# A change to a kernel

A Trainium2 kernel in Tile. Each change is traced through the code before it is run; then its result is given, and at the end why.

## The inputs

From the reference program:

~~~python
D_MODEL = 1024
BATCH = 1
SEQ = 2048
DEPTH = 1
CHUNK = 64
Q_BLOCK = 128
N_MEM = 256
EPS = 1e-6
FOX_HEADS = 8
FOX_HEAD_DIM = 64
FOX_WIDTH = FOX_HEADS * FOX_HEAD_DIM
GDN_HEADS = 4
GDN_HEAD_DIM = 128
GDN_WIDTH = GDN_HEADS * GDN_HEAD_DIM
CONV_K = 4
MEM_HEADS = 4
MEM_HEAD_DIM = 128
MEM_WIDTH = MEM_HEADS * MEM_HEAD_DIM
N_BRANCH = 3
BRANCH_WIDTH = 512
IN_SIZES = (FOX_WIDTH, FOX_WIDTH, FOX_WIDTH, FOX_HEADS, FOX_WIDTH,
            GDN_WIDTH, GDN_WIDTH, GDN_WIDTH, GDN_HEADS, GDN_HEADS, GDN_WIDTH,
            MEM_WIDTH, MEM_WIDTH,
            N_BRANCH * D_MODEL)
N_IN = sum(IN_SIZES)
kernel_name = 'hybrid_fox_gdn_memory_gated_merge'
_drawn_inputs = setup_inputs
def setup_inputs(seed: int = 0) -> dict:
    key = jax.random.key(seed)
    ks = jax.random.split(key, 16)
    f32 = jnp.float32
    x = jax.random.normal(ks[0], (BATCH, SEQ, D_MODEL), f32)
    mem = jax.random.normal(ks[1], (BATCH, N_MEM, D_MODEL), f32)
    norm_g = 1.0 + 0.02 * jax.random.normal(ks[2], (DEPTH, D_MODEL), f32)
    w_in = jax.random.normal(ks[3], (DEPTH, D_MODEL, N_IN), f32) * (D_MODEL ** -0.5)
    b_fg = 1.0 + 3.0 * jax.random.uniform(ks[4], (DEPTH, FOX_HEADS), f32)
    b_merge = 0.02 * jax.random.normal(ks[5], (DEPTH, N_BRANCH * D_MODEL), f32)
    conv_w = jax.random.normal(ks[6], (DEPTH, CONV_K, 3 * GDN_WIDTH), f32) * (CONV_K ** -0.5)
    a_log = jnp.log(jax.random.uniform(ks[7], (DEPTH, GDN_HEADS), f32, 1.0, 16.0))
    dt0 = jnp.exp(jax.random.uniform(ks[8], (DEPTH, GDN_HEADS), f32,
                                     float(np.log(1e-3)), float(np.log(1e-1))))
    dt_bias = dt0 + jnp.log(-jnp.expm1(-dt0))
    gdn_norm_g = 1.0 + 0.02 * jax.random.normal(ks[9], (DEPTH, GDN_HEAD_DIM), f32)
    mem_norm_g = 1.0 + 0.02 * jax.random.normal(ks[10], (DEPTH, D_MODEL), f32)
    w_mem_kv = jax.random.normal(ks[11], (DEPTH, D_MODEL, 2 * MEM_WIDTH), f32) * (D_MODEL ** -0.5)
    w_branch = jax.random.normal(ks[12], (DEPTH, N_BRANCH, BRANCH_WIDTH, D_MODEL), f32) * (BRANCH_WIDTH ** -0.5)
    w_out = jax.random.normal(ks[13], (DEPTH, D_MODEL, D_MODEL), f32) * (0.5 * D_MODEL ** -0.5)
    final_norm_g = 1.0 + 0.02 * jax.random.normal(ks[14], (D_MODEL,), f32)
    return {'x': x, 'mem': mem, 'norm_g': norm_g, 'w_in': w_in, 'b_fg': b_fg,
            'b_merge': b_merge, 'conv_w': conv_w, 'a_log': a_log, 'dt_bias': dt_bias,
            'gdn_norm_g': gdn_norm_g, 'mem_norm_g': mem_norm_g, 'w_mem_kv': w_mem_kv,
            'w_branch': w_branch, 'w_out': w_out, 'final_norm_g': final_norm_g}
def setup_inputs(seed=0):
    import zlib
    import numpy as np
    out = dict(_drawn_inputs(seed))
    spreads = {}
    factors = {'mem': 3.612,
     'norm_g': 8.0,
     'b_merge': 21.69,
     'gdn_norm_g': 64.0,
     'mem_norm_g': 8.0,
     'w_mem_kv': 3.419,
     'final_norm_g': 8.257}
    for name, (base, spread) in spreads.items():
        noise = np.random.default_rng([zlib.crc32(name.encode()), seed]).standard_normal(out[name].shape)
        drawn = base * np.exp(spread * noise) if base else spread * noise
        out[name] = __import__('jax').numpy.asarray(drawn.astype(out[name].dtype))
    for name, factor in factors.items():
        out[name] = (out[name] * factor).astype(out[name].dtype)
    return out
~~~

## The kernel

This version passes the check below. Parts that the changes do not touch are left out, as marked.

~~~python
import collections
import heapq
from contextlib import ExitStack
import concourse.bass as bass
import concourse.tile as tile
from concourse import mybir
from concourse.masks import make_identity
from concourse._compat import with_exitstack
F32 = mybir.dt.float32
F32R = mybir.dt.float32r
BF16 = mybir.dt.bfloat16
AF = mybir.ActivationFunctionType
ALU = mybir.AluOpType
AX = mybir.AxisListType
PSUM = bass.MemoryType.PSUM
DRAM = bass.MemoryType.DRAM
P = 128
EPS = 1e-6
INF = float("inf")
class Plan:
    LAT = 0.35
# ... lines 22 to 30 left out
    def at(self, t, fn):
        self.n += 1
        heapq.heappush(self.events, (t, self.n, fn))
    def op(self, eng, dur, after=0.0):
        start = max(self.t[eng], after)
        self.t[eng] = start + dur
        return start + dur + self.LAT
    def act(self, n, after=0.0):
        return self.op("act", 0.2 + 0.00083 * n, after)
    def dve(self, n, after=0.0):
        return self.op("dve", 0.08 + 0.00104 * n, after)
    def pool(self, n, after=0.0):
        return self.op("pool", 0.1 + 0.0022 * n, after)
    def dma(self, kb=0.0, after=0.0):
# ... lines 45 to 48 left out
    def add(self, gen):
        part = [gen, None]
        try:
            part[1] = next(gen)
        except StopIteration:
            return
        self.parts.append(part)
    def run(self, last):
        last = [last, next(last)]
        def when(part):
            w = part[1][0]
            return w() if callable(w) else w
        while self.parts or last or self.events:
# ... lines 62 to 75 left out
            except StopIteration:
                if part is last:
                    last = None
                else:
                    self.parts.remove(part)
class Feed:
    def __init__(self, pl, n):
        self.pl, self.left, self.asked = pl, n, collections.deque()
    def ask(self, load, use):
        self.asked.append((load, use))
        self.pump()
    def pump(self):
        while self.asked and self.left:
            load, use = self.asked.popleft()
            self.left -= 1
            tile, t = load()
            self.pl.at(t, lambda: self.landed(use, tile))
    def landed(self, use, tile):
        use(tile)
        self.left += 1
        self.pump()
class Stores:
    def __init__(self, pl):
        self.pl, self.q = pl, collections.deque()
    def ask(self, t, fn, tile=True):
        self.q.append((fn, tile))
        self.pl.at(t, lambda: self.go(fn))
    def go(self, fn):
        while any(f is fn for f, _ in self.q):
            self.q.popleft()[0]()
    def leave(self, n):
        while sum(tile for _, tile in self.q) > n:
            self.q.popleft()[0]()
class Ring:
    def __init__(self, pool, tag, n):
        self.pool, self.tag, self.free, self.i = pool, tag, [0.0] * n, 0
    def when(self):
        return self.free[self.i % len(self.free)]
    def take(self, name):
        k = self.i % len(self.free)
        self.i += 1
        self.free[k] = INF
        t = self.pool.tile([P, 512], F32, tag=self.tag, name=name, bufs=len(self.free))
        return t, k
    def done(self, k, t):
        self.free[k] = t
def later(*ws):
    return lambda: max(w() if callable(w) else w for w in ws)
# ... lines 124 to 126 left out
def tile_trunk(ctx, tc, x, mem, norm_g, w_in, w_lg, b_fg, b_mg, conv_w, a_log, dt_b,
               gdn_g, mem_g, w_kv, w_br, w_out, final_g, out):
    nc = tc.nc
    S, D = x.shape
    NM = mem.shape[0]
    KT = D // P
    NG = S // 512
    NCH = S // P
    CPS = min(8, NCH)
    NSET = NCH // CPS
    pl = Plan()
    const = ctx.enter_context(tc.tile_pool(name="const", bufs=1))
    dram = ctx.enter_context(tc.tile_pool(name="dram", bufs=1, space=DRAM))
# ... lines 140 to 143 left out
    ident = const.tile([P, P], F32, name="ident")
# ... lines 145 to 152 left out
    def move(dst, src, kb=0.0, after=0.0):
        nc.sync.dma_start(dst, src)
        return pl.dma(kb, after)
    def load_consts():
        move(gn_col, gdn_g)
        move(bmg, b_mg)
        nc.vector.tensor_scalar(bmg, bmg, 0.5, None, ALU.mult)
        move(cw, conv_w)
    Gt = const.tile([P, NCH, 4], F32, name="Gt")
    Bt = const.tile([P, NCH, 4], F32, name="Bt")
    WQ = const.tile([P, NCH, 4], F32, name="WQ")
    EGL = const.tile([P, NCH, 4], F32, name="EGL")
    dq = [dram.tile([P, 4, 512], F32, name=f"dq{g}") for g in range(NG)]
    dk = [dram.tile([P, 4, 512], F32, name=f"dk{g}") for g in range(NG)]
    dv = [dram.tile([P, 4, 512], F32, name=f"dv{g}") for g in range(NG)]
    dza = [dram.tile([P, 4, 512], F32, name=f"dza{g}") for g in range(NG)]
    dzb = [dram.tile([P, 4, 512], F32, name=f"dzb{g}") for g in range(NG)]
    dzm = [dram.tile([P, 4, 512], F32, name=f"dzm{g}") for g in range(NG)]
    dgq = [dram.tile([P, 4, 12, P], F32, name=f"dgq{g}") for g in range(NG)]
    dgt = [dram.tile([P, 24, 512], F32, name=f"dgt{g}") for g in range(NG)]
    dya = [dram.tile([P, 4, 512], F32, name=f"dya{g}") for g in range(NG)]
    dyb = [dram.tile([P, 4, 512], F32, name=f"dyb{g}") for g in range(NG)]
    dym = [dram.tile([P, 4, 512], F32, name=f"dym{g}") for g in range(NG)]
    dpt = [[dram.tile([P, 8, 512], F32, name=f"dpt{n}_{g}") for g in range(NG)] for n in range(3)]
    dF = dram.tile([2, 8, S], F32, name="dF")
    dG = [dram.tile([4, 512], F32, name=f"dG{g}") for g in range(NG)]
    dkq = [dram.tile([P, 8, P], F32, name=f"dkq{c}") for c in range(NCH)]
    dau = [dram.tile([P, 4, 2, P], F32, name=f"dau{c}") for c in range(NCH)]
# ... lines 181 to 187 stand in the diff
        r = pool.tile([P, n], F32, tag=tag + "r", name=tag + "r")
        nc.vector.reciprocal(r, s)
        t = pool.tile([P, n], F32, tag=tag + "t", name=tag + "t")
        nc.vector.tensor_mul(t, r, r)
        nc.vector.tensor_mul(t, t, src)
        nc.vector.tensor_scalar(t, t, -0.5, 1.5, ALU.mult, ALU.add)
        nc.vector.tensor_mul(dst, r, t)
        return pl.op("dve", 0.4, pl.op("act", 1.5, after))
    HA = list(range((NG + 1) // 2))
    HB = list(range((NG + 1) // 2, NG))
    sA, sB, sW = ExitStack(), ExitStack(), ExitStack()
    wp = sW.enter_context(tc.tile_pool(name="wp", bufs=2, side="right"))
    hpB = sB.enter_context(tc.tile_pool(name="hpB", bufs=1, side="right"))
    hpA = sA.enter_context(tc.tile_pool(name="hpA", bufs=1, side="right"))
    hh = [(hpA if g in HA else hpB).tile([P, KT, 512], F32R, name=f"hh{g}") for g in range(NG)]
    hl = [(hpA if g in HA else hpB).tile([P, KT, 512], F32R, name=f"hl{g}") for g in range(NG)]
    ps1 = ExitStack()
    psw = ps1.enter_context(tc.tile_pool(name="psw", bufs=3, space=PSUM))
    rg, rc = Ring(psw, "g", 3), Ring(psw, "c", 3)
    hready = [INF] * NG
    hhalf = [INF] * 2
    state = {"gates_a": False, "fox": False, "pv": 0}
    done = {}
    def load_x(pool, src, row, bufs):
        xt = pool.tile([P, D], F32, tag="xt", name="xt", bufs=bufs)
        return xt, move(xt, src[row: row + P, :], 512)
    def rms_transposed(pool, load, ntile, g_bc, hi, lo, col0, ring, batch, on_dve=(), parts=1):
        tend = 0.0
        for t0 in range(0, ntile, batch):
# ... lines 217 to 219 left out
            for t in range(t0, t0 + batch):
                xt, td = load(t)
                acc = ss[:, t - t0:t - t0 + 1]
# ... lines 223 to 237 left out
            rs = pool.tile([P, batch], F32, tag="rs", name="rs")
            t1 = rsqrt(pool, rs, ss, batch, "p0", t1)
            for t in range(t0, t0 + batch):
                xt = xts[t - t0]
                nc.vector.scalar_tensor_tensor(xt, xt, rs[:, t - t0:t - t0 + 1], g_bc, ALU.mult, ALU.mult)
                t2 = pl.dve(D, t1)
                for hf in range(KT // 4):
                    yield later(t2, ring.when), 0.44
                    pt, kb = ring.take("ptx")
                    pt = four(pt)
# ... lines 248 to 250 left out
                    sl = (slice(None), slice(hf * 4, hf * 4 + 4), slice(col0 + t * P, col0 + (t + 1) * P))
# ... lines 252 to 257 left out
    def load_w(src, nm, eng_lo=None):
        kt = src.shape[1]
        cell = []
        def load():
            raw = wp.tile([P, kt, P], F32, tag="wraw", name=f"wr_{nm}")
            return raw, move(raw, src, kt * 64)
        def use(raw):
# ... lines 265 to 288 left out
    def ev_copy(dst, i, eng="dve"):
        def f(g, ps):
            t = ev_tile("evc")
            if eng == "dve":
                nc.vector.tensor_copy(t, ps)
                e = pl.dve(512, pl.pe)
            else:
                nc.scalar.copy(t, ps)
                e = pl.act(512, pl.pe)
            outs.ask(e, lambda: move(dst[g][:, i, :], t, 256))
            return e
        return f
    def ev_silu2(dst, i):
        def f(g, ps):
            t = ev_tile("evt")
            nc.scalar.activation(t, ps, AF.Tanh, scale=0.5)
            nc.vector.scalar_tensor_tensor(t, t, 1.0, ps, ALU.add, ALU.mult)
            e = pl.dve(512, pl.act(512, pl.pe))
            outs.ask(e, lambda: move(dst[g][:, i, :], t, 256))
            return e
        return f
    def ev_gate(i):
        def f(g, ps):
            t = ev_tile("evg")
            nc.scalar.activation(t, ps, AF.Tanh, bias=bmg[:, i:i + 1], scale=0.5)
            e = pl.act(512, pl.pe)
            outs.ask(e, lambda: move(dgt[g][:, i, :], t, 256))
            return e
        return f
# ... lines 318 to 324 stand in the diff
                nc.vector.tensor_copy(xb[:, 0:3], prev[0][:, 512:515])
            prev[0] = xb
            nc.scalar.copy(xb[:, 3:515], ps)
            e = pl.act(512, pl.pe)
            t = ev_tile("evv")
            nc.vector.tensor_scalar(t, xb[:, 3:515], cw[:, wi, 3:4], None, ALU.mult)
            for j in range(3):
                nc.vector.scalar_tensor_tensor(t, xb[:, j:j + 512], cw[:, wi, j:j + 1], t, ALU.mult, ALU.add)
            nc.scalar.activation(t, t, AF.Silu)
            outs.ask(pl.act(512, pl.op("dve", 3.3, e)),
                     lambda: move(dgq[g][:, :, i, :], t.rearrange("p (c n) -> p c n", c=4), 256))
            return e
        return f
    def ev_silu(dst, i):
        def f(g, ps):
# ... lines 340 to 342 left out
            outs.ask(e, lambda: move(dst[g][:, i, :], t, 256))
            return e
        return f
    def part_norm():
        with tc.tile_pool(name="p0", bufs=2) as p0:
# ... lines 348 to 352 left out
            move(g_bc, norm_g.partition_broadcast(P), 512)
            first = [load_w(w_in[0], "in0")]
            x0 += [load_x(p0, x, t * P, 6) for t in (2, 3)]
            first.append(load_w(w_in[1], "in1"))
            load_consts()
            state["first"] = first
# ... lines 359 to 365 left out
    def part_logits():
        with tc.tile_pool(name="lg", bufs=1) as lg:
# ... lines 368 to 375 left out
            bias = lg.tile([64, 1], F32, name="lgb")
# ... lines 377 to 391 left out
            t0 = pl.op("dve", 3.0, pl.dma()) + 3.0
            for g in range(NG):
# ... lines 394 to 427 left out
                pt, kb = rg.take("ptlg")
                pt = four(pt)
# ... lines 430 to 455 left out
    NT = NM // P
# ... lines 457 to 462 left out
    def part_memory():
# ... lines 464 to 469 left out
        with tc.tile_pool(name="mn", bufs=1) as mn:
# ... lines 471 to 479 left out
        with tc.tile_pool(name="mm", bufs=2) as mp:
# ... lines 481 to 495 left out
    def part_vt(j, vt, t2):
        yield later(t2, rc.when), 0.22
        pt, kb = rc.take("ptkv")
# ... lines 499 to 518 left out
        prs = []
        for t2 in range(2):
# ... lines 521 to 532 left out
            pr = mp.tile([P, 2, NM], F32, tag="pr", name="pr")
# ... lines 534 to 542 left out
        for t2 in range(2):
# ... lines 544 to 558 left out
        po, kb = rc.take("pom")
# ... lines 560 to 569 left out
    def part_gdn_a():
        with tc.tile_pool(name="ga", bufs=2) as ga:
# ... lines 572 to 578 left out
            for c in range(NCH):
# ... lines 580 to 648 left out
                nc.gpsimd.affine_select(AU[:, :, 0, :], AU[:, :, 0, :], [[0, 4], [1, P]], ALU.is_gt, 0.0,
                                        base=0, channel_multiplier=-1)
# ... lines 651 to 663 left out
    def part_gdn_inv():
        with tc.tile_pool(name="gi", bufs=1) as gi:
# ... lines 666 to 683 left out
    def part_gdn_b():
        gbs = ExitStack()
        gb = gbs.enter_context(tc.tile_pool(name="gb", bufs=1))
# ... lines 687 to 691 left out
        st = {"S": St0, "lev": 0, "chain": 0, "out": 0}
# ... lines 693 to 755 left out
        def chain():
            yield pl.pe + 2.0, 0.0
            for c in range(NCH):
# ... lines 759 to 775 left out
                X = tmp("X", "ch", 3)
# ... lines 777 to 798 left out
                t2 = pl.dve(512, max(pl.pe + pl.LAT, ts))
# ... lines 800 to 806 left out
                st["S"] = Sn
                st["chain"] = c + 1
                pl.add(tail(c, pO, kb, zb))
        def tail(c, pO, kb, zb):
            g, cc = divmod(c, 4)
            so = gb.tile([P, 4], F32, tag="so", name="so")
            jk = gb.tile([P, P], F32, tag="jk2", name="jk2")
            for h in range(4):
                nc.scalar.activation(jk, pO[:, h], AF.Square, accum_out=so[:, h:h + 1])
            nc.vector.scalar_tensor_tensor(so, so, 1.0 / P, WQ[:, c, :], ALU.mult, ALU.add)
            t1 = pl.op("act", 1.4, pl.pe + pl.LAT)
            ro = gb.tile([P, 4], F32, tag="ro", name="ro")
            t1 = rsqrt(gb, ro, so, 4, "gb", t1)
            ob = tmp("ob", "ob", 1)
            nc.vector.tensor_tensor(ob, pO, bc(ro, P), ALU.mult)
            t1 = pl.dve(512, t1)
            rg.done(kb, t1)
            yield later(t1, rc.when), 0.44
            pR, kb = rc.take("pR")
            pR = four(pR)
            for h in range(4):
                nc.tensor.transpose(pR[:, h], ob[:, h], ident)
            nc.vector.scalar_tensor_tensor(zb, pR, gn_col, zb, ALU.mult, ALU.mult)
            e = pl.dve(512, pl.pe + pl.LAT)
            rc.done(kb, e)
            move(dyb[g][:, :, cc * P:(cc + 1) * P], zb, 256, e)
            st["out"] = c + 1
        pl.add(chain())
        pl.add(levels())
        yield (lambda: 0.0 if st["out"] == NCH else INF), 0.0
        gbs.close()
    def part_fox():
        yield (lambda: 0.0 if state["gates_a"] else INF), 0.0
# ... lines 840 to 876 stand in the diff
                nxt = raw(dk[0], "kr")
                for g in range(NG):
                    sl = slice(g * 512, (g + 1) * 512)
                    kr, t0 = nxt
# ... lines 881 to 893 stand in the diff
                for g in range(NG):
# ... lines 895 to 902 stand in the diff
                    vh = V[:, 4 * g:4 * g + 4, 0:64]
# ... lines 904 to 1072 stand in the diff
        yield from part_norm()
        yield from part_logits()
        yield from part_memory()
        yield from part_gdn_a()
        yield from part_gdn_inv()
        yield from part_gdn_b()
        yield from part_fox()
    class Job:
        def __init__(self, src, nm, groups, xs, evac, ready=None, eng_lo=None, mark=None, n=512):
            self.src, self.nm, self.groups, self.xs, self.evac, self.n = src, nm, groups, xs, evac, n
            self.ready, self.eng_lo, self.mark = ready or (lambda g: 0.0), eng_lo, mark
    def dense_jobs(jobs, ring, preload=None):
        loaded = preload or load_w(jobs[0].src, jobs[0].nm, jobs[0].eng_lo)
        for i, job in enumerate(jobs):
            cell = loaded
            for gi, g in enumerate(job.groups):
                dur = 0.68 * job.n / 512
                yield later(there(cell), lambda: job.ready(g), ring.when), dur
                wh, wl, _ = cell
                xh, xl = job.xs(g)
                ps, kb = ring.take(f"pd_{job.nm}_{g}")
                for k in range(wh.shape[1]):
                    mm3k(ps[:, 0:job.n], wh, wl, xh, xl, k)
                    if gi == 0 and k == 0 and i + 1 < len(jobs):
                        loaded = load_w(jobs[i + 1].src, jobs[i + 1].nm, jobs[i + 1].eng_lo)
                    if k < wh.shape[1] - 1:
                        yield 0.0, dur
                ring.done(kb, job.evac(g, ps))
                if job.mark:
                    outs.ask(pl.pe + 6.0, lambda g=g, m=job.mark: done.update({(m, g): True}), False)
    def hx(g):
        return hh[g], hl[g]
    def in_job(j, evac, groups=None, **kw):
        groups = range(NG) if groups is None else groups
        return Job(w_in[j], f"in{j}_{list(groups)[0]}", groups, hx, evac, **kw)
    def dense():
        first = state["first"]
        ps0 = []
        for v in range(2):
            cs = slice(256 * v, 256 * v + 256)
            for i in range(2):
                yield later(there(first[i]), lambda: hhalf[v], rd.when if v == 0 else 0.0), 0.34
                wh, wl, _ = first[i]
# ... lines 1116 to 1124 left out
        for g in range(1, NG):
            for i in range(2):
                wh, wl, _ = first[i]
# ... lines 1128 to 1163 left out
        W = {}
        wb_feed, y_feed = Feed(pl, 2), Feed(pl, 2)
        def load_wb(n, d):
            cell = W[n, d] = []
            def load():
                raw = bp.tile([P, 4, P], F32, tag="wbr", name="wbr", bufs=2)
                return raw, move(raw, w_br[n, d], 256)
            def use(raw):
# ... lines 1172 to 1177 left out
        def load_y1(n, g, k):
            cell = []
            def load():
                raw = bp.tile([P, 512], F32, tag="yr", name="yr", bufs=2)
                return raw, move(raw, src_y[n][g][:, k, :], 256)
            def use(raw):
# ... lines 1184 to 1191 left out
        def branch(n, g, ys, ring, evac, mid, then=None):
            for d in range(8):
# ... lines 1194 to 1199 left out
                wh, wl, _ = W[n, d]
                ps, kb = ring.take(f"pbr{n}_{g}")
                for k in range(4):
                    yield there(ys[k]), 0.68
                    yh, yl, _ = ys[k]
# ... lines 1205 to 1213 left out
        def load_gate(n, g, d, ahead=False):
# ... lines 1215 to 1222 left out
            return None if ahead else gates.pop((n, g, d))
        def gated(ps, ld):
            gt, pp = ld
            nc.vector.scalar_tensor_tensor(gt, gt, 1.0, ps, ALU.add, ALU.mult)
            e = pl.dve(512, pl.pe + pl.LAT)
            w = e
            if pp is not None:
# ... lines 1230 to 1235 left out
            return e
        for d in range(2):
            load_wb(1, d)
        nxt = [load_y(1, 0, range(4))]
        for d in range(2, 8):
            load_wb(1, d)
        seq = [(n, g) for n in (1, 2) for g in range(NG)]
        for i, (n, g) in enumerate(seq):
            def mid():
                if i + 1 < len(seq):
                    nxt.append(load_y(*seq[i + 1], range(4)))
# ... lines 1247 to 1260 stand in the diff
            for k in range(4):
                yield (lambda: 0.0 if (g, k) in ya else INF), 0.0
            yield from branch(0, g, [ya[g, k] for k in range(4)], rd, ev_dram, lambda: None)
            adone[g] = True
        yield (lambda: 0.0 if state["fox"] else INF), 0.0
        psf = ctx.enter_context(tc.tile_pool(name="psf", bufs=2, space=PSUM))
        ra, ro = Ring(psf, "a", 3), Ring(psf, "b", 3)
        f3 = ctx.enter_context(tc.tile_pool(name="f3", bufs=1))
        woh = f3.tile([P, KT, D], F32R, name="woh")
        wol = f3.tile([P, KT, D], F32R, name="wol")
        fg = f3.tile([P, D], F32, name="fg")
        wo = {}
        def load_wo():
# ... lines 1274 to 1277 left out
            move(fg, final_g.partition_broadcast(P), 512)
        pl.add(load_wo())
        merged = {}
        def halves(u, d, n, v, after):
            mh, ml = merged[u][0:2]
            nc.scalar.activation(mh[:, d:d + n], v, AF.Copy, scale=0.5)
            nc.vector.scalar_tensor_tensor(ml[:, d:d + n], v, 0.5, mh[:, d:d + n].bitcast(F32), ALU.mult, ALU.subtract)
# ... lines 1285 to 1287 left out
        def branch_half(u):
            g, v = divmod(u, 2)
            cs = slice(256 * v, 256 * v + 256)
# ... lines 1291 to 1298 left out
            for d in range(0, 8, 2):
# ... lines 1300 to 1305 left out
                for a in range(2):
                    for k in range(4):
                        yield there(W[0, d + a], ya[g, k]), 0.36
                        wh, wl, _ = W[0, d + a]
                        yh, yl, _ = ya[g, k]
# ... lines 1311 to 1322 left out
        def out_half(u):
            mh, ml, tm = merged.pop(u)
            for t in range(2):
# ... lines 1326 to 1348 left out
                rs = f3.tile([P, 1], F32, tag="rs3", name="rs3", bufs=2)
# ... lines 1350 to 1396 left out
def kernel(**inputs):
# ... lines 1398 to 1401 left out
    for name, a in _layout(inputs).items():
        arrays[f"in_{name}"] = a
        args.append(nc.dram_tensor(f"in_{name}", a.shape, mybir.dt.from_np(a.dtype), kind="ExternalInput").ap())
    S, D = arrays["in_x"].shape
    args.append(nc.dram_tensor("out_0", (S, D), F32, kind="ExternalOutput").ap())
# ... lines 1407 to 1410 left out
~~~

## The check

Each version is built for the chip and then run in the instruction-level simulator with its race detector on. The run must end, and the outputs must be finite and agree with the reference within bounds. A version can fail by a data race, a semaphore race, a deadlock, NaN or inf, wrong values, a read of memory that it has not written, or a refusal by the build. The simulator fills memory that was never written with NaN and refuses most reads of bytes that still belong to an earlier tile. Tile gives a tile its slot at its first write; tiles of one tag take their slots in the order in which the code first writes them, while other ready work may be reordered; a deadlock over slots is found when the kernel is built.

## Change 1, to the kernel above

~~~diff
--- before.py
+++ after.py
@@ -181,7 +181,8 @@
     dkv = [dram.tile([P, 8, P], F32, name=f"dkv{c}") for c in range(NCH)]
     dblk = [dram.tile([CPS * 16, 1024], F32, name=f"dblk{s}") for s in range(NSET)]
     dinv = [dram.tile([CPS * 16, 2, 1024], F32, name=f"dinv{s}") for s in range(NSET)]
-    dL = [dram.tile([256], F32, name=f"dL{n}") for n in range(8 * (S // 256))]
+    dL = [dram.tile([512], F32, name=f"dL{n}") for n in range(8 * NG)]
+    dR = [dram.tile([512], F32, name=f"dR{n}") for n in range(8 * NG)]
     def rsqrt(pool, dst, src, n, tag, after):
         s = pool.tile([P, n], F32, tag=tag + "s", name=tag + "s")
         nc.scalar.activation(s, src, AF.Sqrt)
@@ -318,7 +319,7 @@
     def ev_conv(i, wi):
         prev = [None]
         def f(g, ps):
-            xb = hpA.tile([P, 515], F32, tag="xb", name="xb", bufs=2)
+            xb = hpA.tile([P, 544], F32, tag="xb", name="xb", bufs=2)
             if g == 0:
                 nc.vector.memset(xb[:, 0:3], 0.0)
             else:
@@ -840,37 +841,46 @@
         ps1.close()
         fs = ExitStack()
         psx = fs.enter_context(tc.tile_pool(name="psx", bufs=2, space=PSUM))
-        rs, rp, ro = Ring(psx, "s", 2), Ring(psx, "p", 3), Ring(psx, "o", 1)
+        rs, rp, ro, rm = Ring(psx, "s", 2), Ring(psx, "p", 2), Ring(psx, "o", 1), Ring(psx, "m", 1)
         LAG = 2
-        XW = 1024
         fx = fs.enter_context(tc.tile_pool(name="fx", bufs=1))
-        mneg = fx.tile([P, P], BF16, name="mneg")
-        identb = fx.tile([P, P], BF16, name="identb")
+        KA = [fx.tile([P, S], F32R, name=f"KA{i}") for i in range(2)]
+        KB = [fx.tile([P, S], F32R, name=f"KB{i}") for i in range(2)]
+        QA = [fx.tile([P, 512], F32R, name=f"QA{i}") for i in range(2)]
+        QB = [fx.tile([P, 512], F32R, name=f"QB{i}") for i in range(2)]
+        blk = fx.tile([P, 4, P], F32, name="blk")
+        ones = fx.tile([P, P], F32R, name="ones")
+        mneg = fx.tile([P, P], F32, name="mneg")
         nc.gpsimd.memset(mneg, 0.0)
         nc.gpsimd.affine_select(mneg, mneg, [[-1, P]], ALU.is_ge, -1e30, base=0, channel_multiplier=1)
-        nc.vector.tensor_copy(identb, ident)
-        K1 = [fx.tile([P, S], F32R, name=f"K1_{i}") for i in range(2)]
-        K2 = [fx.tile([P, S], F32R, name=f"K2_{i}") for i in range(2)]
-        Q1 = [fx.tile([P, 256], F32R, name=f"Q1_{i}") for i in range(2)]
-        Q2 = [fx.tile([P, 256], F32R, name=f"Q2_{i}") for i in range(2)]
+        mnegT = fx.tile([P, P], F32, name="mnegT")
+        nc.gpsimd.memset(mnegT, 0.0)
+        nc.gpsimd.affine_select(mnegT, mnegT, [[1, P]], ALU.is_ge, -1e30, base=0, channel_multiplier=-1)
         for i in range(2):
             eng = nc.gpsimd if i else nc.vector
-            eng.memset(Q2[i][64:128].bitcast(F32), 0.0)
-            eng.memset(Q2[i][64:66].bitcast(F32), -1.0)
-            eng.memset(K2[i][64:128].bitcast(F32), 0.0)
-            eng.memset(K2[i][64:68].bitcast(F32), 1.0)
-        NU = NCH // 2
+            eng.memset(QA[i][64:128].bitcast(F32), 0.0)
+            eng.memset(QA[i][64:66].bitcast(F32), -1.0)
+            eng.memset(KA[i][64:128].bitcast(F32), 0.0)
+            eng.memset(KA[i][64:68].bitcast(F32), 1.0)
+            eng.memset(KA[i][96:104].bitcast(F32), -1.0)
+        nc.vector.memset(ones.bitcast(F32), 1.0)
+        nc.gpsimd.memset(blk, 1.0)
+        nc.gpsimd.affine_select(blk, blk, [[-2, 4], [0, P]], ALU.is_ge, 0.0, base=-96, channel_multiplier=1)
+        nc.gpsimd.affine_select(blk, blk, [[2, 4], [0, P]], ALU.is_ge, 0.0, base=97, channel_multiplier=-1)
+        mts = [fx.tile([P, 104], F32R, name=f"mt{i}") for i in range(2)]
+        for i in range(2):
+            nc.vector.memset(mts[i].bitcast(F32), 0.0)
         Vs = {}
-        kready, vready, qs_ready = {}, {}, {}
-        prob = {}
-        st = {"sc": 0, "pv": 0}
+        kready, vready, qready, mready = {}, {}, {}, {}
+        st = {"s": 0, "pv": 0}
+        NU = 8 * NG
         def prep():
             for h in range(8):
                 hp, hj = divmod(h, 2)
                 r = slice(64 * hj, 64 * hj + 64)
-                yield (lambda: 0.0 if st["sc"] >= NU * (h - 1) else INF), 0.0
-                K1h, K2h = K1[h % 2], K2[h % 2]
-                move(K2h[64:66].bitcast(F32), dF[:, h, :], 16)
+                yield (lambda: 0.0 if st["s"] >= NG * (h - 1) else INF), 0.0
+                KAh, KBh = KA[h % 2], KB[h % 2]
+                move(KAh[64:66].bitcast(F32), dF[:, h, :], 16)
                 def raw(src, nm):
                     t = fx.tile([64, 512], F32, tag="ld", name=nm, bufs=2)
                     return t, move(t, src[r, hp, :], 128)
@@ -881,13 +891,13 @@
                     yield t0, 0.0
                     if g + 1 < NG:
                         nxt = raw(dk[g + 1], "kr")
-                    nc.scalar.copy(K1h[0:64, sl], kr)
+                    nc.scalar.copy(KAh[0:64, sl], kr)
                     t1 = pl.act(512, pl.pe)
-                    nc.scalar.copy(K1h[64:128, sl], kr)
+                    nc.scalar.copy(KBh[0:64, sl], kr)
                     pl.act(512)
-                    nc.gpsimd.tensor_sub(K2h[0:64, sl], kr, K1h[0:64, sl].bitcast(F32))
+                    nc.gpsimd.tensor_sub(KBh[64:128, sl], kr, KAh[0:64, sl].bitcast(F32))
                     kready[h, g] = pl.pool(512, t1)
-                yield (lambda: 0.0 if st["pv"] >= NU * (h - 1) else INF), 0.0
+                yield (lambda: 0.0 if st["pv"] >= NG * (h - 1) else INF), 0.0
                 V = fx.tile([P, NCH, P], F32R, tag="Vs", name="Vs", bufs=2)
                 Vs[h] = V
                 nxt = raw(dv[0], "vr")
@@ -895,8 +905,8 @@
                     vr, t0 = nxt
                     if g + 1 < NG:
                         nxt = raw(dv[g + 1], "vr")
-                    yield later(t0, rs.when), 0.44
-                    pt, kb = rs.take("ptv")
+                    yield later(t0, rm.when), 0.44
+                    pt, kb = rm.take("ptv")
                     pt = four(pt)
                     for a in range(4):
                         nc.tensor.transpose(pt[:, a, 0:64], vr[:, a * P:(a + 1) * P], ident[0:64, 0:64])
@@ -904,169 +914,183 @@
                     nc.scalar.copy(vh, pt[:, :, 0:64])
                     nc.vector.tensor_sub(V[:, 4 * g:4 * g + 4, 64:128], pt[:, :, 0:64], vh.bitcast(F32))
                     t1 = pl.dve(256, pl.act(256, pl.pe))
-                    rs.done(kb, t1)
+                    rm.done(kb, t1)
                     vready[h, g] = t1
         qraw = {}
         def load_q(n):
-            if n >= 8 * NU:
+            if n >= NU:
                 return
-            h, u = divmod(n, NU)
+            h, G = divmod(n, NG)
             hp, hj = divmod(h, 2)
-            g, uc = divmod(u, 2)
-            qr = fx.tile([64, 256], F32, tag="qr", name="qr", bufs=2)
-            qraw[n] = qr, move(qr, dq[g][64 * hj:64 * hj + 64, hp, uc * 256:uc * 256 + 256], 64)
+            qr = fx.tile([64, 512], F32, tag="qr", name="qr", bufs=2)
+            qraw[n] = qr, move(qr, dq[G][64 * hj:64 * hj + 64, hp, :], 128)
         def split_q(n):
-            h, u = divmod(n, NU)
-            Q1h, Q2h = Q1[n % 2], Q2[n % 2]
+            h, G = divmod(n, NG)
+            QAn, QBn = QA[n % 2], QB[n % 2]
             qr, t = qraw.pop(n)
-            t0 = move(Q2h[66:68].bitcast(F32), dF[:, h, u * 256:(u + 1) * 256], 2)
-            nc.scalar.copy(Q1h[0:64], qr)
-            nc.scalar.copy(Q2h[0:64], qr)
-            t = max(t0, pl.op("act", 0.8, t))
-            if n < 2:
-                nc.vector.tensor_sub(Q1h[64:128], qr, Q1h[0:64].bitcast(F32))
-                qs_ready[n] = pl.dve(256, t)
-            else:
-                nc.gpsimd.tensor_sub(Q1h[64:128], qr, Q1h[0:64].bitcast(F32))
-                qs_ready[n] = pl.pool(256, t)
-        def scores():
+            t0 = move(QAn[66:68].bitcast(F32), dF[:, h, G * 512:(G + 1) * 512], 4)
+            nc.scalar.copy(QAn[0:64], qr)
+            nc.scalar.copy(QBn[64:128], qr)
+            t = max(t0, pl.op("act", 1.25, max(t, pl.pe)))
+            nc.gpsimd.tensor_sub(QBn[0:64], qr, QAn[0:64].bitcast(F32))
+            pl.pool(512, t)
+            qready[n] = t
+        def maxima():
             load_q(0)
             load_q(1)
-            yield qraw[0][1], 0.0
-            split_q(0)
-            for n in range(8 * NU):
-                h, u = divmod(n, NU)
-                g = u // 2
-                K1h, K2h, Q1h, Q2h = K1[h % 2], K2[h % 2], Q1[n % 2], Q2[n % 2]
-                yield (lambda: 0.0 if st["pv"] >= n - 1 else INF), 0.0
-                nmx = fx.tile([P, 2, 4], F32, tag="nmx", name="nmx", bufs=2)
-                mx = fx.tile([P, 2], F32, tag="mx", name="mx", bufs=2)
-                ls = fx.tile([P, 2], F32, tag="ls", name="ls", bufs=2)
-                rl = fx.tile([P, 2], F32, tag="rl", name="rl", bufs=2)
-                lsp = fx.tile([P, 2, 4], F32, tag="lsp", name="lsp", bufs=2)
-                prs = []
-                for j in range(2):
-                    i = 2 * u + j
-                    w_all = (i + 1) * P
-                    nck = (w_all + 511) // 512
-                    pr = fx.tile([P, S], F32, tag="pr", name="pr", bufs=4)
-                    qs = slice(j * P, (j + 1) * P)
-                    for ck in range(nck):
-                        ks = slice(ck * 512, min(w_all, ck * 512 + 512))
+            for n in range(NU):
+                h, G = divmod(n, NG)
+                KAh, QAn, mt = KA[h % 2], QA[n % 2], mts[n % 2]
+                yield later(lambda: qraw[n][1], lambda: 0.0 if st["s"] >= n - 1 else INF), 0.0
+                split_q(n)
+                load_q(n + 2)
+                nmx = fx.tile([P, 4, NG + 1], F32, tag="nmx", name="nmx", bufs=2)
+                nc.vector.memset(nmx, -3e38)
+                dg = fx.tile([P, 4, P], F32, tag="dg", name="dg", bufs=1)
+                for ck in range(G + 1):
+                    for j in range(4):
+                        ks = slice(ck * 512, ck * 512 + (512 if ck < G else (j + 1) * P))
                         w = ks.stop - ks.start
-                        yield later(lambda: qs_ready.get(n, INF), lambda: kready.get((h, ck), INF), rs.when), \
-                            2 * max(0.11, 0.00042 * w) + (0.06 if ck == nck - 1 else 0.0)
-                        ps, kb = rs.take("pss")
-                        nc.tensor.matmul(ps[:, 0:w], Q1h[:, qs], K1h[:, ks], start=True, stop=False)
-                        if ck == nck - 1:
-                            nc.tensor.matmul(ps[:, w - P:w], identb, mneg, start=False, stop=False)
-                        nc.tensor.matmul(ps[:, 0:w], Q2h[:, qs], K2h[:, ks], start=False, stop=True)
-                        nc.vector.tensor_scalar(pr[:, ks], ps[:, 0:w], 1.0, None, ALU.mult, ALU.max,
-                                                accum_out=nmx[:, j, ck:ck + 1])
-                        t1 = pl.dve(w, pl.pe + pl.LAT)
-                        rs.done(kb, t1)
-                    if j == 0 and n + 1 < 8 * NU:
-                        split_q(n + 1)
-                        load_q(n + 2)
-                    nc.vector.tensor_reduce(mx[:, j:j + 1], nmx[:, j, 0:nck], AX.X, ALU.max)
-                    nc.vector.tensor_scalar(mx[:, j:j + 1], mx[:, j:j + 1], -0.125, None, ALU.mult)
-                    t1 = pl.op("dve", 0.4, t1)
-                    pl.add(exps(n, j, w_all, pr, mx, lsp, ls, rl, prs, t1))
-                st["sc"] = n + 1
-        def exps(n, j, w, pr, mx, lsp, ls, rl, prs, t1):
-            ne = (w + XW - 1) // XW
-            for e in range(ne):
-                es = slice(e * XW, min(w, e * XW + XW))
-                yield t1 - 0.4, 0.0
-                nc.scalar.activation(pr[:, es], pr[:, es], AF.Exp, bias=mx[:, j:j + 1], scale=0.125,
-                                     accum_out=lsp[:, j, e:e + 1])
-                t1 = pl.act(es.stop - es.start, t1)
-            if ne > 1:
-                nc.vector.tensor_reduce(ls[:, j:j + 1], lsp[:, j, 0:ne], AX.X, ALU.add)
-            nc.vector.reciprocal(rl[:, j:j + 1], ls[:, j:j + 1] if ne > 1 else lsp[:, j, 0:1])
-            t2 = pl.op("dve", 0.3, t1)
-            prs.append((pr, t1))
-            if j == 1:
-                written[n] = move(dL[n].rearrange("(p j) -> p j", j=2), rl, 4, t2) + 9.0
-                prob[n] = prs
-        z_feed, written = Feed(pl, 2), {}
-        def finish(n, oT, r, hp, g, us):
+                        yield later(qready[n], lambda: kready.get((h, ck), INF), rs.when), max(0.11, 0.000455 * w)
+                        ps, kb = rs.take("psm")
+                        nc.tensor.matmul(ps[:, 0:w], QAn[0:68, j * P:(j + 1) * P], KAh[0:68, ks], start=True, stop=True)
+                        e = pl.pe + pl.LAT
+                        if ck == G:
+                            nc.vector.tensor_tensor(dg[:, j, :], ps[:, w - P:w], mneg, ALU.add)
+                            e = pl.dve(P, e)
+                            w -= P
+                        if w:
+                            nc.vector.tensor_reduce(nmx[:, j, ck:ck + 1], ps[:, 0:w], AX.X, ALU.max)
+                            e = pl.dve(w, e)
+                        rs.done(kb, e)
+                nc.vector.tensor_reduce(nmx[:, :, NG], dg, AX.X, ALU.max)
+                mx = fx.tile([P, 4], F32, tag="mx", name="mx", bufs=2)
+                nc.vector.tensor_reduce(mx, nmx, AX.X, ALU.max)
+                mv = mt[:, 96:104].rearrange("p (j s) -> p j s", s=2)
+                nc.vector.tensor_copy(mv[:, :, 0], mx)
+                nc.vector.tensor_sub(mv[:, :, 1], mx, mv[:, :, 0].bitcast(F32))
+                t1 = pl.op("dve", 1.3, e)
+                yield later(t1, rm.when), 0.12
+                pt, kb = rm.take("ptm")
+                nc.tensor.transpose(pt[0:104, 0:P], mt.bitcast(F32), ident)
+                nc.vector.tensor_tensor(QAn[96:104].rearrange("p (j n) -> p j n", j=4),
+                                        pt[96:104, 0:P].unsqueeze(1).to_broadcast([8, 4, P]), blk[96:104], ALU.mult)
+                mready[n] = pl.dve(512, pl.pe + pl.LAT)
+                rm.done(kb, mready[n])
+        z_feed = Feed(pl, 2)
+        def sums(n, oT, acc, ta):
+            h, G = divmod(n, NG)
+            hp, hj = divmod(h, 2)
+            r = slice(64 * hj, 64 * hj + 64)
+            yield ta - 0.3, 0.0
+            ah = fx.tile([P, 512], F32R, tag="ph", name="ah", bufs=LAG + 1)
+            al = fx.tile([P, 512], F32R, tag="pl", name="al", bufs=LAG + 1)
+            nc.vector.tensor_copy(ah, acc)
+            nc.vector.tensor_sub(al, acc, ah.bitcast(F32))
+            t1 = pl.op("dve", 1.0, ta)
+            yield later(t1, rm.when), 0.46
+            pL, kb = rm.take("pL")
+            nc.tensor.matmul(pL, ones, ah, start=True, stop=False)
+            nc.tensor.matmul(pL, ones, al, start=False, stop=True)
+            Ls = fx.tile([1, 512], F32, tag="Ls", name="Ls", bufs=1)
+            nc.scalar.copy(Ls, pL[0:1])
+            t1 = pl.act(512, pl.pe + pl.LAT)
+            rm.done(kb, t1)
+            yield t1 + 1.5, 0.0
+            t1 = move(dL[n], Ls, 2)
+            yield t1 + 1.5, 0.0
+            lr = fx.tile([P, 4], F32, tag="lr", name="lr", bufs=2)
+            t1 = move(lr, dL[n].rearrange("(p j) -> p j", j=4), 2)
+            yield t1 + 1.5, 0.0
+            rl = fx.tile([P, 4], F32, tag="rl", name="rl", bufs=2)
+            nc.vector.reciprocal(rl, lr)
+            t1 = pl.op("dve", 0.2, pl.pe)
+            yield t1 + 1.5, 0.0
+            t1 = move(dR[n].rearrange("(p j) -> p j", j=4), rl, 2)
+            yield t1 + 4.0, 0.0
             def load():
-                za = fx.tile([64, 256], F32, tag="za", name="za", bufs=2)
-                move(za, dza[g][r, hp, us], 64)
-                zl = fx.tile([64, 256], F32, tag="zl", name="zl", bufs=2)
-                return (za, zl), move(zl, dL[n].partition_broadcast(64), 64)
+                za = fx.tile([64, 512], F32, tag="za", name="za", bufs=2)
+                move(za, dza[G][r, hp, :], 128)
+                zl = fx.tile([64, 512], F32, tag="zl", name="zl", bufs=2)
+                return (za, zl), move(zl, dR[n].partition_broadcast(64), 128)
             def use(zz):
                 za, zl = zz
                 nc.gpsimd.tensor_mul(oT, oT, za)
-                nc.gpsimd.tensor_mul(oT.rearrange("d (j p) -> d j p", j=2), oT.rearrange("d (j p) -> d j p", j=2),
-                                     zl.rearrange("d (p j) -> d j p", j=2))
-                t = pl.pool(512)
-                pl.at(t, lambda: store(t))
+                nc.gpsimd.tensor_mul(oT, oT, zl)
+                t = pl.pool(512, pl.pool(512, pl.pe))
+                pl.at(t + 0.5, lambda: store(t))
             def store(t):
-                move(dya[g][r, hp, us], oT, 64, t)
-                state["pv"] = n + 1
-            pl.at(written.pop(n), lambda: z_feed.ask(load, use))
+                move(dya[G][r, hp, :], oT, 128, t)
+                state["pv"] = max(state["pv"], n + 1)
+                stored.add(n)
+            z_feed.ask(load, use)
+        stored = set()
         def values():
-            for n in range(8 * NU):
-                h, u = divmod(n, NU)
-                hp, hj = divmod(h, 2)
-                g, uc = divmod(u, 2)
-                r = slice(64 * hj, 64 * hj + 64)
-                us = slice(uc * 256, uc * 256 + 256)
-                yield (lambda: max(t for _, t in prob[n]) if n in prob else INF), 0.0
-                prs = prob.pop(n)
-                yield ro.when, 0.0
-                po, ko = ro.take("po")
-                po = po[:, 0:256]
+            for n in range(NU):
+                h, G = divmod(n, NG)
+                KAh, KBh, QAn, QBn = KA[h % 2], KB[h % 2], QA[n % 2], QB[n % 2]
+                NT = 4 * G + 4
+                yield (lambda: mready.get(n, INF)), 0.0
+                acc = fx.tile([P, 512], F32, tag="acc", name="acc", bufs=2)
+                ta = 0.0
                 held = []
-                def pv(v, ph, plo):
-                    last = v == u
-                    for b in range(2):
-                        dst = po[:, P:256] if last and b == 1 else po
-                        src = slice(256, 384 if last else 512) if b else slice(0, 256)
-                        Vk = Vs[h][:, 2 * v + b, :]
-                        nc.tensor.matmul(dst, Vk, ph[:, src], start=(v == 0 and b == 0), stop=False)
-                        if v or b:
-                            nc.tensor.matmul(dst, Vk, plo[:, src], start=False, stop=False)
-                for v in range(u + 1 + LAG):
-                    if v <= u:
-                        last = v == u
-                        yield rp.when, 0.33 if last else 0.44
-                        pt, kb = rp.take("ptp")
-                        for b in range(2):
-                            for j in range(2):
-                                if last and b == 1 and j == 0:
-                                    continue
-                                o0 = 256 * b if last and b == 1 else 256 * b + P * j
-                                nc.tensor.transpose(pt[:, o0:o0 + P],
-                                                    prs[j][0][:, (2 * v + b) * P:(2 * v + b + 1) * P], ident)
-                        w = 384 if last else 512
+                po = None
+                for t in range(NT + LAG):
+                    if t < NT:
+                        c0 = max(0, t - 4 * G) * P
+                        w = 512 - c0
+                        ks = slice(t * P, (t + 1) * P)
+                        yield rp.when, 2 * max(0.11, 0.000455 * w)
+                        ps, kb = rp.take("pst")
+                        nc.tensor.matmul(ps[:, 0:w], KAh[:, ks], QAn[:, c0:512], start=True, stop=False)
+                        nc.tensor.matmul(ps[:, 0:w], KBh[:, ks], QBn[:, c0:512], start=False, stop=True)
+                        p = fx.tile([P, 512], F32, tag="p", name="p", bufs=3)
+                        t1 = pl.pe + pl.LAT
+                        if t >= 4 * G:
+                            nc.vector.tensor_tensor(ps[:, 0:P], ps[:, 0:P], mnegT, ALU.add)
+                            t1 = pl.dve(P, t1)
+                        nc.scalar.activation(p[:, 0:w], ps[:, 0:w], AF.Exp, scale=0.125)
+                        t1 = pl.act(w, t1)
+                        rp.done(kb, t1)
                         ph = fx.tile([P, 512], F32R, tag="ph", name="ph", bufs=LAG + 1)
-                        plo = fx.tile([P, 512], F32R, tag="pl" if v else "pl0", name="plo", bufs=LAG + 1 if v else 1)
-                        nc.scalar.copy(ph[:, 0:w], pt[:, 0:w])
-                        nc.vector.tensor_sub(plo[:, 0:w], pt[:, 0:w], ph[:, 0:w].bitcast(F32))
-                        t1 = pl.dve(w, pl.act(w, pl.pe + pl.LAT))
-                        rp.done(kb, t1)
-                        if v == 0:
+                        plo = fx.tile([P, 512], F32R, tag="pl" if t else "pl0", name="plo", bufs=LAG + 1 if t else 1)
+                        nc.scalar.copy(ph[:, 0:w], p[:, 0:w])
+                        t2 = pl.act(w, t1)
+                        nc.vector.tensor_sub(plo[:, 0:w], p[:, 0:w], ph[:, 0:w].bitcast(F32))
+                        t2 = pl.dve(w, t2)
+                        if t:
+                            nc.gpsimd.tensor_add(acc[:, c0:512], acc[:, c0:512], p[:, 0:w])
+                            ta = pl.pool(w, max(ta, t1))
+                        else:
                             plo0 = plo
-                        held.append((v, ph, plo, t1))
-                    if v >= LAG:
-                        v0, ph, plo, t1 = held.pop(0)
-                        yield later(t1, lambda: vready.get((h, v0 // 2), INF)), 0.44
-                        pv(v0, ph, plo)
-                nc.tensor.matmul(po, Vs[h][:, 0, :], plo0[:, 0:256], start=False, stop=True)
-                yield (lambda: 0.0 if state["pv"] >= n - 1 else INF), 0.0
-                oT = fx.tile([64, 256], F32, tag="oT", name="oT", bufs=2)
+                            nc.vector.tensor_copy(acc, p)
+                            ta = pl.op("dve", 0.35, t1)
+                        held.append((t, c0, w, ph, plo, t2))
+                        if t == NT - 1:
+                            st["s"] = n + 1
+                    if t >= LAG:
+                        t0, c0, w, ph, plo, t2 = held.pop(0)
+                        if po is None:
+                            yield ro.when, 0.0
+                            po, ko = ro.take("po")
+                        yield later(t2, lambda: vready.get((h, t0 // 4), INF)), 2 * max(0.11, 0.000455 * w)
+                        Vk = Vs[h][:, t0, :]
+                        nc.tensor.matmul(po[:, c0:512], Vk, ph[:, 0:w], start=(t0 == 0), stop=False)
+                        if t0:
+                            nc.tensor.matmul(po[:, c0:512], Vk, plo[:, 0:w], start=False, stop=False)
+                nc.tensor.matmul(po, Vs[h][:, 0, :], plo0, start=False, stop=True)
+                yield (lambda: 0.0 if n < OB or n - OB in stored else INF), 0.0
+                oT = fx.tile([64, 512], F32, tag="oT", name="oT", bufs=OB)
                 nc.scalar.activation(oT, po[64:128], AF.Copy, scale=0.5)
                 nc.vector.scalar_tensor_tensor(oT, po[0:64], 0.5, oT, ALU.mult, ALU.add)
-                ro.done(ko, pl.dve(256, pl.act(256, pl.pe + pl.LAT)))
-                finish(n, oT, r, hp, g, us)
+                ro.done(ko, pl.dve(512, pl.act(512, pl.pe + pl.LAT)))
                 st["pv"] = n + 1
+                pl.add(sums(n, oT, acc, ta))
+        OB = 3
         pl.add(values())
-        pl.add(scores())
+        pl.add(maxima())
         pl.add(prep())
-        yield (lambda: 0.0 if state["pv"] == 8 * NU else INF), 0.0
+        yield (lambda: 0.0 if state["pv"] == NU else INF), 0.0
         fs.close()
         state["fox"] = True
     def part_side():
@@ -1247,14 +1271,13 @@
             yield from branch(n, g, nxt.pop(0), rd, ev_dram, mid, seq[i + 1] if i + 1 < len(seq) else None)
         def fox_at(n):
             return lambda: 0.0 if state["pv"] >= n else INF
-        NU = NCH // 2
         ya = {}
         adone = [False] * NG
         def load_ya():
             for g in range(NG):
                 yield (lambda: 0.0 if g < 2 or adone[g % 2] else INF), 0.0
                 for k in range(4):
-                    yield fox_at((2 * k + 1) * NU + 2 * g + 2), 0.0
+                    yield fox_at((2 * k + 1) * NG + g + 1), 0.0
                     ya[g, k] = load_y(0, g, [k])[0]
         pl.add(load_ya())
         for g in range(min(2, NG)):
~~~

### Trace

1. Hunks in order.
- Hunk 1: `dL` grows to `[512]` with 8·NG = 32 tiles; new DRAM tiles `dR`.
- Hunk 2: `xb` (tag "xb", `hpA`) widens from 515 to 544 columns.
- Hunk 3: PSUM rings become s 2, p 2, o 1, m 1; new tiles `KA, KB, QA, QB, blk, ones, mnegT, mts`; `mneg` becomes F32; NU = 32.
- Hunk 4: the K split goes to `KAh`, `KBh`; a GpSimd subtract writes `KBh[64:128]`.
- Hunk 5: `ptv` moves to ring `rm`.
- Hunk 6: `maxima`, `sums`, a new `values`; tags "ph", "pl", "p", "acc", "oT" (bufs 3); the part ends at `state["pv"] == NU`.
- Hunk 7: the `fox_at` threshold counts units of 512 queries.

2. Hunks 1, 2, 5 and banks. The accesses to `xb` stay within 0:515. The fox rings hold 2+2+1+1 = 6 banks, the same as 2+3+1 before. `rm` has one slot, and each taker (`ptv`, `ptm`, `pL`) calls `rm.done` without a yield in between, so no holder blocks another.

3. Operands and partitions.
- `eng.memset(KA[i][96:104]...)` and `QAn[96:104]` start at 96, a quadrant start.
- `nc.gpsimd.tensor_sub(KBh[64:128, sl], kr, KAh[0:64, sl]...)` reads both inputs from partition 0 and writes at 64. The old `nc.gpsimd.tensor_sub(Q1h[64:128], qr, Q1h[0:64]...)` had that form. The Trainium skill ("VectorE: DVE Perf Modes") says the back end compares the start partitions of SBUF inputs, and these are equal.
- No GpSimd instruction names PSUM: `acc`, `p`, `oT`, `za`, `zl` are SBUF.
- Each new VectorE instruction has at most one PSUM input: `ps` with `mneg`, `pt` with `blk`, `ps` with `mnegT`.
- The transpose takes `mt` [128,104] into `pt[0:104, 0:P]` with the full `ident`; K = 128 on both sides.

4. Who writes before the first read?
- `KA`: rows 64:128 by memset, 64:66 by the `dF` move, 0:64 per column group in `prep`. `KB` rows 0:128 per group.
- `maxima` for unit (h,G) waits on `kready[h, ck]` for ck = 0..G, and `values` waits on `mready[n]`. So key blocks t < 4G+4 of `KBh` are traced before they are read.
- `QA`, `QB`: `split_q` fills `QB` whole; `QA[96:104]` is written before `mready[n]`.
- `mts` is zeroed, `nmx` is set to -3e38, and `dg[:, j]` is written for j = 0..3 at ck == G.
- `acc`: at t = 0, c0 = 0 and w = 512 for every G, so `tensor_copy(acc, p)` reads a fully written `p`. `plo0` is full too.
No unwritten read shows.

5. Arithmetic. With KA = [kh; F; 1,1; −1 at 96:104] and QA = [qh; −1,−1; F; m], the first matmul gives kh·qh − F_k + F_q − m. KB·QB = kh·ql + kl·qh. The two selects keep `blk` at 1 where p−96−2j ≥ 0 and 97+2j−p ≥ 0, so at rows 96+2j and 97+2j. These are the hi and lo columns of `mv[:, j, :]`. `mneg` keeps key ≤ query with queries on partitions, and `mnegT` keeps query ≥ key with keys on partitions. For G = 0, t = 1: c0 = 128, w = 384, and the diagonal block is `ps[:, 0:P]`. At t = 3, w = 128. Masked entries become −1e30 before `Exp` and give 0. `lr` and `rl` use the same `(p j)` view on both DRAM trips, so `dR[n]` is in query order.

6. PSUM bits. `po` starts with t0 = 0 over all 512 columns; later matmuls add into `po[:, c0:512]`. The VectorE add into `ps` follows the `stop=True` matmul, and the next user of the bank starts anew. The accumulation holds.

7. Reuse of `QA[n % 2]` and `KA[h % 2]`. `split_q(n)` waits for `st["s"] >= n - 1`, set after the last score matmul of unit n−2. `prep` waits for `st["s"] >= NG*(h-1)`: for h = 2 that is 4, all units of head 0. The overwrites are traced after the readers.

8. Tag "qr", bufs 2. Tiles 0 and 1 are loaded first; `load_q(n + 2)` follows `split_q(n)`, the reader of the slot it needs. The slot frees without a cycle.

9. Tags "ph" and "pl", bufs LAG+1 = 3, now shared with `sums`. Can `ah` form a slot cycle? In `values`, trip t writes `ph_t` while `ph_{t-2}` and `ph_{t-1}` are held: three live tiles until `pv(t-2)` is traced. Between them lies `yield later(t2, vready...)`. If `sums` resumes there, `ah` is a fourth tile and needs the release of `ph_{t-2}`, by `pv(t-2)`, traced later. That matmul needs nothing from `ah`, and `pL` is traced after a further yield. If `sums` resumes at the `rp.when` yield, `ah` takes the third slot; then `ph_t` needs either `pL` or `pv(t-2)`. Both can run without `ph_t`. `pL` needs the `rm` bank, whose earlier holders release independently. Tile reorders ready work, so no cycle follows.

10. Tag "oT", bufs 3: unit n waits for `n - OB in stored`, so the slot's last reader is traced. `po` is read right after; closed by that yield.

11. Store order. `state["pv"] = max(state["pv"], n + 1)` stands for "all units up to n stored". Can unit n be stored before n−1? `sums(n)` is added after `values(n)`, and walks the same chain of yields. The risky pair is a long unit followed by a short one: n = 3 (16 blocks), then n = 4 (4 blocks). `ta` of n = 3 ends on the Pool queue, and the Pool adds of n = 4 come after it on `pl.t["pool"]`, so its `ta` is later. `z_feed` serves asks in order and the store times rise with the Pool clock. An inversion is not shown; the scheduler lines 62 to 75 are left out.

12. Thresholds. `dya[g][:, k]` needs heads 2k and 2k+1 at group g; the later unit is (2k+1)·4+g, stored when pv reaches that plus 1. For k = 3, g = 3: 28+4 = 32 = NU. It agrees.

13. Space per partition in `fx`, in KiB. Before: K 32, Q 4, pr 32, Vs 16, ld 4, ph/pl/pl0 14, qr/za/zl/oT 8, masks 0.5: about 110.5. After: K 32, Q 8, blk 2, ones and masks 1.5, mts 1, Vs 16, ld 4, qr 4, dg 2, ph/pl/pl0 14, Ls 2, za/zl 8, acc 4, p 6, oT 6: about 110.5, plus small tags. `xb` adds 2·116 bytes. Growth is near zero; the total cannot be formed.

14. The DMA `move(dL[n], Ls, 2)` pairs a [512] destination with a [1,512] source, equal in element count. Whether the builder wants equal ranks, the Trainium skill does not say; nothing printed refuses it.

15. Weighing. No certain fault is found. The riskiest new accesses are `ah`/`al` in the three-slot tags, and the `dya` read gated by the `max` counter; `fox_at((2 * k + 1) * NG + g + 1)` with in-order stores closes the latter. The remaining risks are a build refusal on shape or space, and a slot deadlock. The forecast is a pass.

Verdict before the run: it passes the check (chance of passing: 57 in 100).

### Result

The version passed the check. It also gave the right result on a Trainium2 chip.

## Why change 1 passed

A near version produced NaN or inf:

~~~text
NonfiniteError: dt.float32@pst_12258_set:[[512, 128], [1, 512]]_acted has 1603 nonfinite elements, 2.44598388671875%
~~~

From that version to this one:

~~~diff
--- before.py
+++ after.py
@@ -854,4 +854,7 @@
         nc.gpsimd.memset(mneg, 0.0)
         nc.gpsimd.affine_select(mneg, mneg, [[-1, P]], ALU.is_ge, -1e30, base=0, channel_multiplier=1)
+        mnegT = fx.tile([P, P], F32, name="mnegT")
+        nc.gpsimd.memset(mnegT, 0.0)
+        nc.gpsimd.affine_select(mnegT, mnegT, [[1, P]], ALU.is_ge, -1e30, base=0, channel_multiplier=-1)
         for i in range(2):
             eng = nc.gpsimd if i else nc.vector
@@ -1043,11 +1046,11 @@
                         nc.tensor.matmul(ps[:, 0:w], KBh[:, ks], QBn[:, c0:512], start=False, stop=True)
                         p = fx.tile([P, 512], F32, tag="p", name="p", bufs=3)
+                        t1 = pl.pe + pl.LAT
+                        if t >= 4 * G:
+                            nc.vector.tensor_tensor(ps[:, 0:P], ps[:, 0:P], mnegT, ALU.add)
+                            t1 = pl.dve(P, t1)
                         nc.scalar.activation(p[:, 0:w], ps[:, 0:w], AF.Exp, scale=0.125)
-                        t1 = pl.act(w, pl.pe + pl.LAT)
+                        t1 = pl.act(w, t1)
                         rp.done(kb, t1)
-                        if t >= 4 * G:
-                            nc.gpsimd.affine_select(p[:, 0:P], p[:, 0:P], [[1, P]], ALU.is_ge, 0.0, base=0,
-                                                    channel_multiplier=-1)
-                            t1 = pl.op("pool", 0.5, t1)
                         ph = fx.tile([P, 512], F32R, tag="ph", name="ph", bufs=LAG + 1)
                         plo = fx.tile([P, 512], F32R, tag="pl" if t else "pl0", name="plo", bufs=LAG + 1 if t else 1)
~~~

The fragile place is the `Exp` on the diagonal block in `values`. The shift m comes from `maxima`, where `dg[:, j, :]` is `ps + mneg`, so m is the maximum over visible keys only (key ≤ query). For `t >= 4 * G`, `ps[:, 0:P]` also holds scores of future keys, and m does not bound them. The rule comes from the code: a maximum taken over visible keys' scores bounds only those scores.

The line that keeps it right is `nc.vector.tensor_tensor(ps[:, 0:P], ps[:, 0:P], mnegT, ALU.add)`, placed before `nc.scalar.activation(p[:, 0:w], ps[:, 0:w], AF.Exp, scale=0.125)`. Masked entries enter as about −1.25e29 and give 0.

The near version had no `mnegT` and zeroed `p[:, 0:P]` with `affine_select` after the `Exp`. An fp32 exponential overflows once 0.125·(s − m) passes about 88.7, so s − m above about 710. The message names an activation of `pst` over [128, 512]; w = 512 on a diagonal block means t = 4G. It counts 1603 of 65536 elements, 2.446%. That fits within the 128·127/2 = 8128 future-key entries of one block, likely their place. The simulator stopped at the activation itself; whether the later select would have hidden the infinities on a chip was not run.

The trace in hindsight. Step 5 decided it: "Masked entries become −1e30 before `Exp` and give 0". It checked the mask's orientation and position, but did not state that m covers visible keys only, which is why the order matters. Step 11 rested on left-out scheduler lines, and step 9 on Tile's reordering, argued without them. The pass settles steps 13 and 14 (the space fits, the [512] from [1,512] move builds) and step 9 (no slot deadlock). It shows step 11's store order harmless for this schedule only.

To carry over. When a softmax takes its maximum in a separate masked pass and recomputes the scores, check that the mask reaches the diagonal block before the `Exp`, since that maximum does not bound masked entries.
